# A change to a kernel

A Trainium2 kernel in raw Bass. Each change is traced through the code before it is run; then its result is given, and at the end why.

## The inputs

From the reference program:

~~~python
D_MODEL = 1024
BATCH = 1
SEQ = 256
DEPTH = 2
GLA_HEADS = 4
GLA_DK = 64
GLA_DV = 128
GLA_KEY = GLA_HEADS * GLA_DK
GLA_VAL = GLA_HEADS * GLA_DV
GATE_RANK = 16
GATE_NORMALIZER = 16.0
CHUNK = 64
CONV_CH = 512
CONV_WIDTH = 31
MIX_WIDTH = GLA_VAL + CONV_CH
IN_COLS = 2 * GLA_KEY + 2 * GLA_VAL + GATE_RANK + 2 * CONV_CH
D_FF = 2816
N_EXPERTS = 8
TOP_K = 2
N_DENSE = (DEPTH + 1) // 2
N_MOE = DEPTH // 2
EPS = 1e-6
kernel_name = "hybrid_gla_conformer_moe_trunk"
_drawn_inputs = setup_inputs
def setup_inputs(seed: int = 0) -> dict:
    key = jax.random.key(seed)
    ks = jax.random.split(key, 24)
    f32 = jnp.float32
    nrm = lambda k, s, sc: jax.random.normal(k, s, f32) * sc
    D = D_MODEL
    return {
        "x": jax.random.normal(ks[0], (BATCH, SEQ, D), f32),
        "ln1_w": 1.0 + nrm(ks[1], (DEPTH, D), 0.02),
        "w_in": nrm(ks[2], (DEPTH, D, IN_COLS), D ** -0.5),
        "w_gate_up": nrm(ks[3], (DEPTH, GATE_RANK, GLA_KEY), GATE_RANK ** -0.5),
        "b_gate": nrm(ks[4], (DEPTH, GLA_KEY), 0.1),
        "gla_norm_w": 1.0 + nrm(ks[5], (DEPTH, GLA_DV), 0.02),
        "conv_w": nrm(ks[6], (DEPTH, CONV_WIDTH, CONV_CH), CONV_WIDTH ** -0.5),
        "conv_b": nrm(ks[7], (DEPTH, CONV_CH), 0.02),
        "cn_w": 1.0 + nrm(ks[8], (DEPTH, CONV_CH), 0.02),
        "cn_b": nrm(ks[9], (DEPTH, CONV_CH), 0.02),
        "w_out": nrm(ks[10], (DEPTH, MIX_WIDTH, D), MIX_WIDTH ** -0.5),
        "ln2_w": 1.0 + nrm(ks[11], (DEPTH, D), 0.02),
        "wd_gate": nrm(ks[12], (N_DENSE, D, D_FF), D ** -0.5),
        "wd_up": nrm(ks[13], (N_DENSE, D, D_FF), D ** -0.5),
        "wd_down": nrm(ks[14], (N_DENSE, D_FF, D), D_FF ** -0.5),
        "w_router": nrm(ks[15], (N_MOE, D, N_EXPERTS), D ** -0.5),
        "we_gate": nrm(ks[16], (N_MOE, N_EXPERTS, D, D_FF), D ** -0.5),
        "we_up": nrm(ks[17], (N_MOE, N_EXPERTS, D, D_FF), D ** -0.5),
        "we_down": nrm(ks[18], (N_MOE, N_EXPERTS, D_FF, D), D_FF ** -0.5),
        "final_norm_w": 1.0 + nrm(ks[19], (D,), 0.02),
    }
def setup_inputs(seed=0):
    import zlib
    import numpy as np
    out = dict(_drawn_inputs(seed))
    spreads = {}
    factors = {}
    for name, (base, spread) in spreads.items():
        noise = np.random.default_rng([zlib.crc32(name.encode()), seed]).standard_normal(out[name].shape)
        drawn = base * np.exp(spread * noise) if base else spread * noise
        out[name] = __import__('jax').numpy.asarray(drawn.astype(out[name].dtype))
    for name, factor in factors.items():
        out[name] = (out[name] * factor).astype(out[name].dtype)
    return out
~~~

## The kernel

This version passes the check below. Parts that the changes do not touch are left out, as marked.

~~~python
from contextlib import ExitStack
import concourse.bass as bass
from concourse import mybir
F32 = mybir.dt.float32
F32R = mybir.dt.float32r
I32 = mybir.dt.int32
U8 = mybir.dt.uint8
ALU = mybir.AluOpType
ACT = mybir.ActivationFunctionType
AX = mybir.AxisListType.X
P = 128
UNIT = 2048
# ... lines 13 to 17 left out
def trunk(nc, x, ln1_w, w_in, w_gate_up, b_gate, gla_norm_w, conv_w, conv_b, cn_w, cn_b, w_out,
          ln2_w, wd_gate, wd_up, wd_down, w_router, we_gate, we_up, we_down, final_norm_w, out):
    _, T, D = x.shape
    L, _, IN_COLS = w_in.shape
    RANK, KEY = w_gate_up.shape[1:]
    DV = gla_norm_w.shape[1]
    TAPS, CH = conv_w.shape[1:]
    VAL = w_out.shape[1] - CH
    HEADS = VAL // DV
# ... lines 27 to 29 left out
    TT, KD, CT, KT = T // P, D // P, CH // P, KEY // P
# ... lines 31 to 35 left out
    IN_AT = {"Q": 0, "K": KEY, "CA0": OFF_CA, "CB0": OFF_CB, "CA1": OFF_CA + 256, "CB1": OFF_CB + 256,
# ... lines 37 to 40 left out
    N_IN, N_OUT = len(IN_AT), w_out.shape[1] // 256
# ... lines 42 to 75 left out
    with ctx:
        def sem(name):
            return ctx.enter_context(nc.semaphore(name))
        def on(stack):
            return lambda name, shape, dt=F32: stack.enter_context(nc.sbuf_tensor(name, shape, dt))
# ... lines 81 to 87 left out
        t_hi = sb("t_hi", [P, KD, T], F32R)
        t_lo = sb("t_lo", [P, KD, T], F32R)
        lnw = sb("lnw", [P, D])
        ident = sb("ident", [P, P])
        ones = sb("ones", [P, P])
# ... lines 93 to 100 left out
        eps = sb("eps", [P, 1])
# ... lines 102 to 135 left out
        cu = sm("cu", [P, CT, PAD + T])
        c_sq = cu[:].rearrange("p c t -> p (c t)")[:, 0:CT * T]
        acc = sm("acc", [P, CT, T])
        c_rms = cum[:, 0, :]
        gr_t = Difs[0:RANK, 1, 0, :]
        cgate = acc[:, 2:4, :]
        diag = sm("diag", [P, DIAGS, P])
        o_ss = sm("o_ss", [P, TT * HEADS])
# ... lines 144 to 156 left out
        xs_hi, y_hi = (t_hi[:].rearrange("p a b -> p (a b)")[:, D * k:D * (k + 1)] for k in range(2))
        xs_lo, y_lo = (t_lo[:].rearrange("p a b -> p (a b)")[:, D * k:D * (k + 1)] for k in range(2))
# ... lines 159 to 173 left out
        before = se("before", [P, P])
# ... lines 175 to 177 left out
        WBS = ctx.enter_context(nc.psum_tensor("WBS", [P, 4, 512], F32))
        WB = [WBS[:, i, :] for i in range(4)]
        raw_ready = [sem(f"raw_ready{i}") for i in range(RAW)]
        x_ready = [sem(f"x_ready{t}") for t in range(TT)]
        first_lnw_ready = sem("first_lnw_ready")
        rows_ready, lnw_ready = sem("rows_ready"), sem("lnw_ready")
        small_ready = sem("small_ready")
        hi_ready, lo_ready, unit_used = sem("hi_ready"), sem("lo_ready"), sem("unit_used")
        pool_step, consts_ready, turned_rows, params_ready = sem("pool_step"), sem("consts_ready"), sem("turned_rows"), sem("params_ready")
        small_hi, small_lo, router_ready = sem("small_hi"), sem("small_lo"), sem("router_ready")
        squared, rooted, inverted, normed = sem("squared"), sem("rooted"), sem("inverted"), sem("normed")
        h_turned, t_hi_ready, t_lo_ready = sem("h_turned"), sem("t_hi_ready"), sem("t_lo_ready")
        tile_done = sem("tile_done")
        added = sem("added")
        half_done, half_added, x_turned, xT_ready = sem("half_done"), sem("half_added"), sem("x_turned"), sem("xT_ready")
        gr_done, gr_copied, logit_done = (sem(s) for s in ("gr_done", "gr_copied", "logit_done"))
        cgate_ready, cu_ready, pads_ready = (sem(s) for s in ("cgate_ready", "cu_ready", "pads_ready"))
        diag_ready, diag_used = sem("diag_ready"), sem("diag_used")
        conv_step = [sem(f"conv_step{c}") for c in range(CT)]
        gate_abs, gate_exp, gate_ln, gate_min, gate_sub, cum_ready = (sem(s) for s in ("gate_abs", "gate_exp", "gate_ln", "gate_min", "gate_sub", "cum_ready"))
        qk_ready, v_ready = sem("qk_ready"), sem("v_ready")
        dif_ready, decay_ready, qkE_ready, level_done, level_read = (sem(s) for s in (
            "dif_ready", "decay_ready", "qkE_ready", "level_done", "level_read"))
# ... lines 201 to 208 stand in the diff
        d_turned = sem("d_turned")
        logits_done, route_step, lead_exp, choice_ready, places_done, meta_ready, lead_ready = (sem(s) for s in (
            "logits_done", "route_step", "lead_exp", "choice_ready", "places_done", "meta_ready", "lead_ready"))
        cur_ready, sel_ready, gathered, xs_hi_ready, xs_lo_ready = (sem(s) for s in (
            "cur_ready", "sel_ready", "gathered", "xs_hi_ready", "xs_lo_ready"))
        picked_ready = sem("picked_ready")
        egate_ready, eact_ready, eT_done, eT_hi_ready, eT_lo_ready = (sem(s) for s in (
            "egate_ready", "eact_ready", "eT_done", "eT_hi_ready", "eT_lo_ready"))
        y_hi_ready, y_lo_ready, scattered, quad_added, selT_done, selT_ready = (sem(s) for s in (
            "y_hi_ready", "y_lo_ready", "scattered", "quad_added", "selT_done", "selT_ready"))
        out_stored = sem("out_stored")
        h_stored, rows_ready_at, xg_ready, xg_turned = sem("h_stored"), sem("rows_ready_at"), sem("xg_ready"), sem("xg_turned")
        rows_taken = sem("rows_taken")
# ... lines 222 to 225 left out
        zeros_stored, y_stored, y_loaded, y_summed, dest_ready = (sem(s) for s in (
            "zeros_stored", "y_stored", "y_loaded", "y_summed", "dest_ready"))
        block = ctx.enter_context(nc.Block())
        LEVELS = [P, 64, 32, 16, 8, 4, 2, 1, 0]
        COARSE, FINE = 3, 6
        COARSE_READS = [2, 4, 8]
        PV_BG, PV_CB, PV_CW, PV_CBB, PV_GN = 0, KT, KT + CT, KT + 2 * CT, KT + 3 * CT
        BY_VECTOR = 19
        EARLY = 18
        DVE_CONV = [(c, w) for w in range(EARLY) for c in (0, 1)]
        for w in range(max(TAPS - EARLY, BY_VECTOR)):
            DVE_CONV += [(c, w + EARLY) for c in (0, 1) if w + EARLY < TAPS] + [(2, w)] * (w < BY_VECTOR)
        PE_CONV = [(3, w) for w in range(TAPS)] + [(2, w) for w in range(BY_VECTOR, TAPS)]
        STEPS = [TAPS, TAPS, BY_VECTOR + 1, 1]
        IN_BANK = {"V0": 0, "V1": 3, "CA0": 1, "CB0": 2, "CA1": 1, "CB1": 2, "G0": 0, "G1": 1}
        TURN_BANKS = [[0, 1, 1, 2], [0, 1, 1, 3], [0, 1, 1, 2], [0, 1, 2, 3]]
        def in_bank(name):
            return YB[:, 2 + "QK".index(name), :] if name in "QK" else WB[IN_BANK[name]]
        def turn_bank(j, q):
            return WB[TURN_BANKS[j][q]]
        def o_banks(k):
            return WBS[:, k:k + 2, :].rearrange("p a c -> p (a c)")
        def slot_use(n):
            return n % RAW, n // RAW + 1
        def hi_slot(n):
            return (n - MOE0) % (RING if n < MOE0 else MOE_RING)
        def hi_before(n):
            return n - (RING if n < MOE0 + MOE_RING else MOE_RING)
# ... lines 254 to 257 left out
        def _(sp):
            def small(l):
                sp.dma_start(gr_raw[:, l], w_in[l, :, OFF_R:OFF_R + RANK].rearrange("(k p) c -> p k c", p=P)).then_inc(small_ready, 16)
                sp.dma_start(tap_rows[0:TAPS * CT, l, :], conv_w[l].rearrange("w (c p) -> (w c) p", p=P)).then_inc(rows_ready, 16)
                for src, at0, k in ((b_gate, PV_BG, KT), (conv_b, PV_CB, CT), (cn_w, PV_CW, CT), (cn_b, PV_CBB, CT), (gla_norm_w, PV_GN, 1)):
# ... lines 263 to 273 left out
            def load_mixer(l):
# ... lines 275 to 283 left out
                for i, j in enumerate([0, 1, 2, 3]):
                    load(BASE[l] + N_IN + i, w_out[l, 256 * j:256 * (j + 1), :].rearrange("(k p) n -> p k n", p=P), 2)
# ... lines 286 to 325 left out
        def _(pool):
# ... lines 327 to 334 left out
            step(pool.memset(eps[:], EPS))
            step(pool.memset(ones[:], 1.0))
# ... lines 337 to 409 left out
        def _(act):
            def hi(n, item=None):
# ... lines 412 to 419 left out
                act.activation(w_hi[:, hi_slot(n), :], raw[slot][:], ACT.Copy).then_inc(hi_ready, 1)
# ... lines 421 to 424 left out
            def square(j, t, unread=None):
                act.activation(h[:, t, :] if unread is None else unread, X[:, t, :], ACT.Square, accum_out=ss[:, t:t + 1]).then_inc(squared, 1)
                act.wait_ge(squared, TT * j + t + 1)
                act.activation(rstd[:, t:t + 1], ss[:, t:t + 1], ACT.Sqrt, scale=1.0 / D, bias=eps[:]).then_inc(rooted, 1)
            def turned(j, t):
                for g in range(2):
                    q = 2 * t + g
                    act.wait_ge(h_turned, 4 * j + q + 1)
                    act.activation(t_hi[:, 4 * g:4 * g + 4, P * t:P * (t + 1)], turn_bank(j, q).rearrange("p (k t) -> p k t", k=4),
                                   ACT.Copy).then_inc(t_hi_ready, 1)
# ... lines 435 to 442 left out
            def mixer(l):
                b = BASE[l]
                def decays(n):
                    Dif = Difs[:, n % 2]
                    act.wait_ge(dif_ready, 8 * l + n + 1)
                    if n == 0:
                        act.activation(Dif[:, :, 0:P], Dif[:, :, 0:P], ACT.Exp, scale=1.0 / 16.0)
                        act.activation(Dif[:, :, P:T], cum[:, :, P:T], ACT.Exp, scale=1.0 / 16.0).then_inc(decay_ready, 1)
                    else:
                        act.activation(Dif, Dif, ACT.Exp, scale=1.0 / 16.0).then_inc(decay_ready, 1)
                def v_half(g):
                    after_unit(number_of(l, f"V{g}"))
                    act.activation(v[:, :, 256 * g:256 * (g + 1)], in_bank(f"V{g}").rearrange("p (t c) -> p t c", t=TT),
                                   ACT.Copy).then_inc(v_ready, 1)
                def coarse(n):
# ... lines 458 to 461 left out
                    for r in range(2):
                        bank = YB[:, 2 * (n % 2) + r, :]
                        if n == 0:
                            act.activation(attx[:, r].rearrange("p a i -> p (a i)"), bank[:, 0:2 * P], ACT.Copy).then_inc(coarse_read, 1)
                            continue
                        for p0 in range(0, P, 2 * s):
                            act.activation(att[p0:p0 + s, r, :, p0 + s:p0 + 2 * s],
                                           bank.rearrange("p (a i) -> p a i", i=P)[p0:p0 + s, :, p0 + s:p0 + 2 * s],
                                           ACT.Copy).then_inc(coarse_read, 1)
                def conv_gate(g):
# ... lines 472 to 474 left out
                    if g == 0 and l:
                        act.wait_ge(c_silu, CT * l)
# ... lines 477 to 479 left out
                def diagonals(count):
                    for c, w in PE_CONV[made[0]:made[0] + count]:
# ... lines 482 to 484 left out
                        act.activation(diag[:, made[0] % DIAGS, :], ident[:], ACT.Copy, scale=taps[:, l, w, c:c + 1]).then_inc(diag_ready, 1)
# ... lines 486 to 492 left out
                for k in range(KT):
                    act.activation(Difs[:, 0, k, :], YB[:, 1, T * k:T * (k + 1)], ACT.Abs,
                                   bias=pv[:, l, PV_BG + k:PV_BG + k + 1]).then_inc(gate_abs, 1)
                act.wait_ge(gate_abs, KT * (l + 1))
                act.activation(Difs[:, 0], Difs[:, 0], ACT.Exp, scale=-1.0).then_inc(gate_exp, 1)
                act.wait_ge(gate_exp, l + 1)
                act.activation(Difs[:, 0], Difs[:, 0], ACT.Ln, bias=1.0).then_inc(gate_ln, 1)
# ... lines 500 to 508 left out
                act.activation(qk[:, 1].rearrange("p k t -> p (k t)"), in_bank("Q"), ACT.Copy, scale=DK ** -0.5).then_inc(qk_ready, 1)
                after_unit(number_of(l, "K"))
                act.activation(qk[:, 0].rearrange("p k t -> p (k t)"), in_bank("K"), ACT.Copy).then_inc(qk_ready, 1)
# ... lines 512 to 534 left out
                preload(ACT.Silu)
                act.wait_ge(level_done, 9 * l + 7)
                for g in range(2):
                    after_unit(number_of(l, f"G{g}"))
                    act.activation(og[:, 512 * g:512 * (g + 1)], in_bank(f"G{g}"), ACT.Silu).then_inc(og_ready, 1)
                diagonals(13)
                act.wait_ge(o_done, l + 1)
                act.activation(o_sq, o_banks(0), ACT.Square).then_inc(o_squared, 1)
                preload(ACT.Sqrt)
                diagonals(4)
                act.wait_ge(o_summed, l + 1)
                act.activation(o_ss[:], o_ss[:], ACT.Sqrt, scale=1.0 / DV, bias=eps[:]).then_inc(o_rooted, 1)
                diagonals(len(PE_CONV))
                act.wait_ge(o_turned, l + 1)
                act.activation(t_hi[:, 0:HEADS, :].rearrange("p h t -> p (h t)"), o_banks(0), ACT.Copy,
                               scale=pv[:, l, PV_GN:PV_GN + 1]).then_inc(mix_hi, 1)
# ... lines 551 to 569 stand in the diff
            act.wait_ge(x_ready[0], 16)
            square(0, 0)
            turned(0, 0)
            act.wait_ge(x_ready[1], 16)
            square(0, 1)
            hi(0)
            turned(0, 1)
            act.wait_ge(small_ready, 16 * (L + 2))
            for l in range(L):
                act.activation(gr_hi[:, l], gr_raw[:, l], ACT.Copy).then_inc(small_hi, 1)
# ... lines 580 to 586 left out
            def dense_gate(c, n):
# ... lines 588 to 590 left out
                act.activation(dg[:], WB[c % 2][:], ACT.Silu).then_inc(dgate_ready, 1)
            def dense_turn(c, n_free):
# ... lines 593 to 598 left out
                act.activation(dT_hi[:, c % 2].rearrange("p f t -> p (f t)"), YB[:, 0, :] if c == 0 else dact[:], ACT.Copy).then_inc(dT_hi_ready, 1)
# ... lines 600 to 616 left out
            preload(ACT.Sqrt)
# ... lines 618 to 623 left out
            for g in range(2):
                act.wait_ge(gathered, g + 1)
                act.activation(xs_hi[:, 4 * g:4 * g + 4, :], YB[:, 2 + g, :].rearrange("p (k j) -> p k j", k=4), ACT.Copy).then_inc(
                    [xs_half_ready, xs_hi_ready][g], 1)
            def xs_half(g, count):
                act.wait_ge(xg_turned, count)
                act.activation(xs_hi[:, 4 * g:4 * g + 4, :], WB[2 * g].rearrange("p (k j) -> p k j", k=4), ACT.Copy).then_inc(
                    [xs_half_ready, xs_hi_ready][g], 1)
            def y_part():
                act.activation(y_hi, YB[:, 0:2, :].rearrange("p a c -> p (a c)"), ACT.Copy, scale=slot_gate[:]).then_inc(y_hi_ready, 1)
            def expert(i, prev, stored=True):
                preload(ACT.Silu)
                for u in range(N_FF):
                    if u >= 2:
                        hi(MOE0 + u, i)
                    if u == 2 and prev is not None:
                        act.wait_ge(unit_used, i * N_FF + MOE0)
                        if stored:
                            if prev >= 2:
                                act.wait_ge(y_stored, 16 * (prev - 1))
                            act.activation(h[:, prev % 2, :], YB[:, 0:2, :].rearrange("p a c -> p (a c)"), ACT.Copy,
                                           scale=slot_gate[:]).then_inc(y_hi_ready, 1)
                        else:
                            y_part()
                    for c in range(EC):
                        if TURN[c] + 2 == u:
                            act.wait_ge(eT_done, i * EC + (c + 1))
                            w = 4 if c < EC - 1 else 2
                            act.activation(eT_hi[:, 0:w, :], YB[:, 3, 0:P * w].rearrange("p (f t) -> p f t", f=w), ACT.Copy).then_inc(eT_hi_ready, 1)
                        if GATE_END[c] + 2 == u:
# ... lines 654 to 656 left out
                            act.activation(eg[:, 0:w], WB[c % 2][:, 0:w], ACT.Silu).then_inc(egate_ready, 1)
# ... lines 658 to 675 left out
            for half in range(2):
# ... lines 677 to 680 left out
                act.activation(y_hi[:, HALF * half:HALF * (half + 1)], YB[:, half, :], ACT.Copy, scale=slot_gate[:]).then_inc(end_hi, 1)
# ... lines 682 to 687 left out
            act.activation(h[:, 1, HALF:], h[:, 1, HALF:], ACT.Copy, scale=rstd[:, 1:2]).then_inc(normed, 1)
        @block.vector
        def _(dve):
            def lo(n, item=None):
# ... lines 692 to 696 left out
                dve.tensor_tensor(w_lo[slot][:], raw[slot][:], w_hi[:, hi_slot(n), :].bitcast(F32), ALU.subtract).then_inc(lo_ready, 1)
            def normalize(j, t):
                m = TT * j + t + 1
                dve.wait_ge(rooted, m)
                dve.reciprocal(rstd[:, t:t + 1], rstd[:, t:t + 1]).then_inc(inverted, 1)
# ... lines 702 to 704 left out
                dve.scalar_tensor_tensor(out=h[:, t, :], in0=X[:, t, :], scalar=rstd[:, t:t + 1], in1=lnw[:],
                                         op0=ALU.mult, op1=ALU.mult).then_inc(normed, 1)
            def turned(j, t):
                for g in range(2):
# ... lines 709 to 711 left out
                    dve.tensor_tensor(t_lo[dst], turn_bank(j, q).rearrange("p (k t) -> p k t", k=4), t_hi[dst].bitcast(F32),
                                      ALU.subtract).then_inc(t_lo_ready, 1)
            def residual(t):
                dve.tensor_tensor(X[:, t, :], X[:, t, :], YB[:, 2 * t:2 * t + 2, :].rearrange("p a c -> p (a c)"),
                                  ALU.add).then_inc(added, 1)
# ... lines 717 to 727 left out
            def mixer(l):
                b = BASE[l]
                def conv_input(g):
                    dve.wait_ge(cgate_ready, 2 * l + g + 1)
                    dve.wait_ge(pads_ready, 3 * (l + 1))
                    dve.tensor_tensor(cu[:, 2 * g:2 * g + 2, PAD:], cgate, in_bank(f"CA{g}").rearrange("p (c t) -> p c t", c=2),
                                      ALU.mult).then_inc(cu_ready, 1)
                done = [0]
                def conv(count):
                    for c, w in DVE_CONV[done[0]:done[0] + count]:
                        if w == 0:
                            dve.wait_ge(cu_ready, 2 * l + c // 2 + 1)
                            dve.tensor_scalar(acc[:, c, :], cu[:, c, 0:T], taps[:, l, 0, c:c + 1],
                                              pv[:, l, PV_CB + c:PV_CB + c + 1], ALU.mult, ALU.add).then_inc(conv_step[c], 1)
                        else:
                            dve.wait_ge(conv_step[c], STEPS[c] * l + w)
                            dve.scalar_tensor_tensor(out=acc[:, c, :], in0=cu[:, c, w:w + T], scalar=taps[:, l, w, c:c + 1],
                                                     in1=acc[:, c, :], op0=ALU.mult, op1=ALU.add).then_inc(conv_step[c], 1)
                    done[0] += count
                def differences(n):
# ... lines 748 to 753 left out
                    if s == P:
                        dve.tensor_tensor(Dif[:, :, 0:P], cum[:, :, P - 1:P].broadcast_to([P, KT, P]), cum[:, :, 0:P],
                                          ALU.subtract).then_inc(dif_ready, 1)
# ... lines 757 to 762 left out
                    dve.tensor_tensor(dst[:, :, s:], blocks[:, :, s:], ref, ALU.subtract).then_inc(dif_ready, 1)
                def halves(a, step, s):
                    return bass.AP(a.tensor, a.offset, [list(a.ap[0]), [step + s, 2], [2 * s, KT * T // (2 * s)], [1, s]])
                def decayed(n):
# ... lines 767 to 772 left out
                    dve.tensor_tensor(halves(qkE[n % 2], KT * T, s), halves(qk[:], KT * T, s), halves(Difs[:, n % 2], 0, s),
                                      ALU.mult).then_inc(qkE_ready, 1)
# ... lines 775 to 787 left out
                if l == 0:
# ... lines 789 to 792 left out
                    dve.tensor_tensor(rt[:], rt_raw[:], YB[:, 2, ln_at:ln_at + KD].unsqueeze(2).broadcast_to([P, KD, NE]),
                                      ALU.mult).then_inc(router_ready, 1)
                    dve.tensor_copy(pv[:].rearrange("p l c -> p (l c)"),
                                    YB[:, 2, L * TAPS * CT:L * (TAPS * CT + NPV)]).then_inc(params_ready, 1)
# ... lines 797 to 807 left out
                for k in range(KT):
                    ins = dve.tensor_scalar(cum[:, k, :], YB[:, 1, T * k:T * (k + 1)], pv[:, l, PV_BG + k:PV_BG + k + 1], 0.0,
                                            ALU.add, ALU.min)
# ... lines 811 to 813 left out
                dve.tensor_tensor(cum[:], cum[:], Difs[:, 0], ALU.subtract).then_inc(gate_sub, 1)
# ... lines 815 to 817 left out
                for k in range(KT):
                    for t in range(TT):
                        c = cum[:, k, P * t:P * (t + 1)]
                        ins = dve.tensor_tensor_scan(c, ones[:], c, 0.0, ALU.mult, ALU.add)
# ... lines 822 to 868 left out
                dve.tensor_reduce(o_ss[:], o_sq.rearrange("p (a c) -> p a c", c=DV), AX, ALU.add).then_inc(o_summed, 1)
                conv(4)
                dve.wait_ge(o_rooted, l + 1)
                dve.reciprocal(o_ss[:], o_ss[:]).then_inc(o_inverted, 1)
                dve.wait_ge(o_inverted, l + 1)
                dve.wait_ge(og_ready, 2 * (l + 1))
                for t in range(TT):
                    for hd in range(HEADS):
                        a = HEADS * t + hd
                        gate = og.rearrange("p (g t c) -> p g t c", g=2, t=TT)[:, hd // 2, t, DV * (hd % 2):DV * (hd % 2 + 1)]
                        ins = dve.scalar_tensor_tensor(out=o_sq[:, DV * a:DV * (a + 1)], in0=WB[t][:, DV * hd:DV * (hd + 1)],
                                                       scalar=o_ss[:, a:a + 1], in1=gate, op0=ALU.mult, op1=ALU.mult)
                ins.then_inc(o_gated, 1)
                conv(6)
                dve.wait_ge(mix_hi, l + 1)
                dve.scalar_tensor_tensor(out=t_lo[:, 0:HEADS, :].rearrange("p h t -> p (h t)"),
                                         in0=o_banks(0), scalar=pv[:, l, PV_GN:PV_GN + 1],
                                         in1=t_hi[:, 0:HEADS, :].rearrange("p h t -> p (h t)").bitcast(F32),
                                         op0=ALU.mult, op1=ALU.subtract).then_inc(mix_lo, 1)
                conv(len(DVE_CONV))
# ... lines 889 to 909 stand in the diff
            normalize(0, 1)
            lo(0)
            turned(0, 1)
            dve.wait_ge(small_hi, L)
            for l in range(L):
                dve.tensor_tensor(gr_lo[:, l], gr_raw[:, l], gr_hi[:, l].bitcast(F32), ALU.subtract).then_inc(small_lo, 1)
            lo(1)
            mixer(0)
            d0 = DENSE0
            seam(1, DENSE0 - 1)
            lo(d0 + 2)
            def dense_act(c, n):
# ... lines 922 to 925 left out
                dve.tensor_tensor(dact[:], dg[:], WB[2 + c % 2][:], ALU.mult).then_inc(dact_ready, 1)
            def dense_turn(c):
                dve.wait_ge(dT_hi_ready, c + 1)
                dve.tensor_tensor(dT_lo[:, c % 2].rearrange("p f t -> p (f t)"), YB[:, 0, :] if c == 0 else dact[:],
                                  dT_hi[:, c % 2].rearrange("p f t -> p (f t)").bitcast(F32), ALU.subtract).then_inc(dT_lo_ready, 1)
# ... lines 931 to 955 left out
            for half in range(2):
# ... lines 957 to 961 left out
                dve.tensor_tensor(part, part, YB[:, 2 + half, :], ALU.add).then_inc([half_added, added][half], 1)
# ... lines 963 to 975 left out
            def each(col):
                return col.broadcast_to(list(wide))
# ... lines 978 to 982 left out
            def largest(values, k, onehot):
                step(dve.tensor_reduce(top[:, :, k], values, AX, ALU.max))
                step(dve.tensor_tensor(eq, values, each(top[:, :, k:k + 1]), ALU.is_equal))
                step(dve.tensor_tensor(score, eq, prefer, ALU.mult))
# ... lines 987 to 989 left out
            step(dve.scalar_tensor_tensor(out=l2, in0=first, scalar=NEG, in1=lg, op0=ALU.mult, op1=ALU.add))
            largest(l2, 1, second)
            dve.tensor_tensor(chosen, first, second, ALU.add).then_inc(choice_ready, 1)
            step(dve.tensor_tensor(lead[:, :, 5], top[:, :, 1], top[:, :, 0], ALU.subtract))
            dve.tensor_tensor(lead[:, :, 0], lead[:, :, 5], rstd[:], ALU.mult).then_inc(lead_ready, 1)
            dve.wait_ge(consts_ready, 6 + EXTRA)
            dve.wait_ge(places_done, 1)
            step(dve.scalar_tensor_tensor(out=place, in0=YB[:, 1, 0:TT * NE].rearrange("p (t e) -> p t e", t=TT), scalar=1.0,
                                          in1=chosen, op0=ALU.add, op1=ALU.mult))
            step(dve.tensor_scalar(place, place, -1.0, None, ALU.add))
# ... lines 1000 to 1002 left out
            step(dve.tensor_scalar(score, second, float(T), 1.0, ALU.mult, ALU.add))
# ... lines 1004 to 1038 left out
            def y_part(count):
                dve.wait_ge(y_hi_ready, count)
                dve.scalar_tensor_tensor(out=y_lo, in0=YB[:, 0:2, :].rearrange("p a c -> p (a c)"), scalar=slot_gate[:],
                                         in1=y_hi.bitcast(F32), op0=ALU.mult, op1=ALU.subtract).then_inc(y_lo_ready, 1)
            def xs_part(count):
                for g, ready in enumerate((xs_half_ready, xs_hi_ready)):
                    half = slice(4 * g, 4 * g + 4)
                    dve.wait_ge(ready, count)
                    dve.tensor_tensor(xs_lo[:, half, :], WB[2 * g].rearrange("p (k j) -> p k j", k=4),
                                      xs_hi[:, half, :].bitcast(F32), ALU.subtract).then_inc([xs_lo_half_ready, xs_lo_ready][g], 1)
            def add_quad(r, count, bank):
# ... lines 1050 to 1053 left out
                dve.tensor_tensor(dst, dst, bank, ALU.add).then_inc(quad_added, 1)
            for g, ready in enumerate((xs_half_ready, xs_hi_ready)):
                half = slice(4 * g, 4 * g + 4)
                dve.wait_ge(ready, 1)
                dve.tensor_tensor(xs_lo[:, half, :], YB[:, 2 + g, :].rearrange("p (k j) -> p k j", k=4),
                                  xs_hi[:, half, :].bitcast(F32), ALU.subtract).then_inc([xs_lo_half_ready, xs_lo_ready][g], 1)
# ... lines 1060 to 1075 left out
            def tables():
# ... lines 1077 to 1092 left out
                dve.tensor_scalar(meta[:, 0:1], rank[:, 0:1, NE - 1], float(NE - 1), None, ALU.add).then_inc(meta_ready, 1)
            def expert(i, prev, stored=True):
                for u in range(N_FF):
# ... lines 1096 to 1106 left out
                    for c in range(EC):
                        if TURN[c] + 2 == u:
                            dve.wait_ge(eT_hi_ready, i * EC + (c + 1))
                            w = 4 if c < EC - 1 else 2
                            dve.tensor_tensor(eT_lo[:, 0:w, :], YB[:, 3, 0:P * w].rearrange("p (f t) -> p f t", f=w),
                                              eT_hi[:, 0:w, :].bitcast(F32), ALU.subtract).then_inc(eT_lo_ready, 1)
                        if UP_END[c] + 2 == u:
# ... lines 1114 to 1116 left out
                            dve.tensor_tensor(eact[:, 0:w], eg[:, 0:w], WB[2 + c % 2][:, 0:w], ALU.mult).then_inc(eact_ready, 1)
# ... lines 1118 to 1140 left out
            for half in range(2):
                cols = slice(HALF * half, HALF * (half + 1))
                dve.wait_ge(end_hi, half + 1)
                dve.scalar_tensor_tensor(out=y_lo[:, cols], in0=YB[:, half, :], scalar=slot_gate[:], in1=y_hi[:, cols].bitcast(F32),
                                         op0=ALU.mult, op1=ALU.subtract).then_inc(end_lo, 1)
            for n, r in enumerate((0, 1, 2, 3)):
# ... lines 1147 to 1149 left out
                dve.tensor_tensor(dst, dst, WB[r], ALU.add).then_inc(quad_added, 1)
            dve.wait_ge(quad_added, last * 4 + 5)
            dve.tensor_tensor(h[:, 1, HALF:], X[:, 1, HALF:], lnw[:, HALF:], ALU.mult).then_inc(end_scaled, 1)
            normalize(4, 0)
            dve.wait_ge(rooted, 5 * TT)
            dve.reciprocal(rstd[:, 1:2], rstd[:, 1:2]).then_inc(inverted, 1)
            dve.wait_ge(inverted, 5 * TT)
            dve.scalar_tensor_tensor(out=h[:, 1, 0:HALF], in0=X[:, 1, 0:HALF], scalar=rstd[:, 1:2], in1=lnw[:, 0:HALF],
                                     op0=ALU.mult, op1=ALU.mult).then_inc(normed, 1)
        @block.tensor
        def _(pe):
# ... lines 1161 to 1168 left out
            def channels_unit(n, bank, between=None):
                hi, lo = (w.rearrange("p (k c) -> p k c", k=KD) for w in unit(n))
                for f in range(2):
                    dst = bank[:, T * f:T * (f + 1)]
                    if f and between is not None:
                        between()
                    for k in range(KD):
                        cols = slice(P * f, P * (f + 1))
                        pe.matmul(dst, lo[:, k, cols], t_hi[:, k, :], start=(k == 0), stop=False)
                        pe.matmul(dst, hi[:, k, cols], t_hi[:, k, :], start=False, stop=False)
                        ins = pe.matmul(dst, hi[:, k, cols], t_lo[:, k, :], start=False, stop=(k == KD - 1))
                ins.then_inc(unit_used, 1)
            def narrow(dst, small_hi_part, small_lo_part, j):
                for k in range(KD):
                    if k in (0, 4):
                        turned(j, 2 + k // 4)
                    pe.matmul(dst, small_lo_part[:, k, :], t_hi[:, k, :], start=(k == 0), stop=False)
                    pe.matmul(dst, small_hi_part[:, k, :], t_hi[:, k, :], start=False, stop=False)
                    ins = pe.matmul(dst, small_hi_part[:, k, :], t_lo[:, k, :], start=False, stop=(k == KD - 1))
                return ins
            def tokens_half(n, bank, t, j=None):
                hi, lo = (w.rearrange("p (k c) -> p k c", k=KD) for w in unit(n))
                dst = bank[:, 256 * t:256 * (t + 1)]
                for k in range(KD):
                    tok = slice(P * t, P * (t + 1))
                    if j is not None and k in (0, 4):
                        turned(j, 2 * t + k // 4)
                    pe.matmul(dst, t_hi[:, k, tok], hi[:, k, :], start=(k == 0), stop=False)
                    pe.matmul(dst, t_hi[:, k, tok], lo[:, k, :], start=False, stop=False)
                    ins = pe.matmul(dst, t_lo[:, k, tok], hi[:, k, :], start=False, stop=(k == KD - 1))
# ... lines 1199 to 1203 left out
            def down_half(n, a_hi, a_lo, k0, t, first=False, last=False, between=None):
                hi, lo = (w.rearrange("p (k c) -> p k c", k=2) for w in unit(n))
                tok = slice(P * t, P * (t + 1))
                for k in range(2):
                    if k and between is not None:
                        between()
                    for a, w, s, e in ((a_hi, hi, True, False), (a_hi, lo, False, False), (a_lo, hi, False, True)):
                        for half in range(2):
                            ins = pe.matmul(YB[:, 2 * t + half, :], a[:, k0 + k, tok], w[:, k, HALF * half:HALF * (half + 1)],
# ... lines 1213 to 1215 left out
                elif last:
                    ins.then_inc(tile_done, 1)
            def down_unit(n, a_hi, a_lo, k0, first, between=None):
                hi, lo = (w.rearrange("p (k c) -> p k c", k=2) for w in unit(n))
                for k in range(2):
                    for t in range(TT):
                        tok = slice(P * t, P * (t + 1))
                        if between is not None and (k, t) == (1, 0):
                            between()
                        for a, w, s in ((a_hi, hi, True), (a_hi, lo, False), (a_lo, hi, False)):
                            for half in range(2):
                                ins = pe.matmul(YB[:, 2 * t + half, :], a[:, k0 + k, tok], w[:, k, HALF * half:HALF * (half + 1)],
                                                start=(first and k == 0 and s), stop=False)
                ins.then_inc(unit_used, 1)
            def last_two(j, n, parts):
                for i, (a_hi, a_lo, k0) in enumerate(parts):
# ... lines 1232 to 1241 stand in the diff
                    return
                for i, (a_hi, a_lo, k0) in enumerate(parts):
                    down_half(n + i, a_hi, a_lo, k0, 1, last=(i == 1), between=(lambda: turn_h(j, 0)) if i else None)
            def down_last(n, a_hi, a_lo, k0):
                hi, lo = (w.rearrange("p (k c) -> p k c", k=2) for w in unit(n))
                for half in range(2):
                    for k in range(2):
                        for a, w in ((a_hi, hi), (a_hi, lo), (a_lo, hi)):
                            ins = pe.matmul(YB[:, 2 + half, :], a[:, k0 + k, P:T], w[:, k, HALF * half:HALF * (half + 1)],
                                            start=False, stop=(k == 1 and a is a_lo))
# ... lines 1252 to 1274 left out
            def mixer(l):
# ... lines 1276 to 1288 left out
                def conv(count):
                    for c, w in PE_CONV[done[0]:done[0] + count]:
                        m = len(PE_CONV) * l + done[0]
                        bank = WB[3][:, 0:T] if c == 3 else WB[3][:, T:2 * T]
# ... lines 1293 to 1296 left out
                def level(n):
# ... lines 1298 to 1304 left out
                    elif n >= 2:
                        pe.wait_ge(level_read, 2 * (FINE * l + n - 1 - COARSE))
                    if n == 0:
                        pairs = [(hp, hp, slice(0, P), slice(P, T)) for hp in range(2)]
                    else:
                        pairs = [(2 * t + hp, hp, slice(P * t, P * (t + 1)), slice(P * t, P * (t + 1))) for t in range(TT) for hp in range(2)]
                    for place, hp, js, is_ in pairs:
                        for r in range(2):
                            rows = slice(DK * r, DK * (r + 1))
# ... lines 1314 to 1331 left out
                channels("CA0", between=gate_logits)
# ... lines 1333 to 1368 left out
                for hd in range(HEADS):
                    hp, r = divmod(hd, 2)
                    vs = slice(DV * hd, DV * (hd + 1))
                    pe.matmul(WB[0][:, vs], att[:, r, hp, :], v[:, 0, vs], start=True, stop=True)
                    pe.matmul(WB[1][:, vs], attx[:, r, hp, :], v[:, 0, vs], start=True, stop=False)
                    ins = pe.matmul(WB[1][:, vs], att[:, r, 2 + hp, :], v[:, 1, vs], start=False, stop=True)
                ins.then_inc(o_done, 1)
                conv(16)
                pe.wait_ge(o_gated, l + 1)
                for hd in range(HEADS):
                    for t in range(TT):
                        a = HEADS * t + hd
                        c0 = T * (hd % 2) + P * t
                        ins = pe.transpose(WB[hd // 2][:, c0:c0 + P], o_sq[:, DV * a:DV * (a + 1)], ident[:])
                ins.then_inc(o_turned, 1)
# ... lines 1384 to 1401 stand in the diff
                for l in range(L):
                    n = TAPS * CT
                    pe.transpose(YB[:, 2, n * l:n * (l + 1)], tap_rows[0:n, l, :], ident[0:n, 0:n]).then_inc(turned_rows, 1)
                m = L * NPV + KD
                pe.transpose(YB[:, 2, L * n:L * n + m], pv_rows[0:m, :], ident[0:m, 0:m]).then_inc(turned_rows, 1)
            pe.wait_ge(pool_step, 2)
            mixer(0)
            n = DENSE0
            tokens_half(n, WB[0], 0, 1)
            tokens_half(n + 1, WB[2], 0)
            turn_h(1, 1)
            tokens_half(n, WB[0], 1, 1)
            tokens_half(n + 1, WB[2], 1)
            n += 2
            for c in range(1, CHUNKS):
                if c >= 2:
                    pe.wait_ge(dact_ready, c - 1)
                channels_unit(n, WB[c % 2])
# ... lines 1420 to 1427 left out
                channels_unit(n + 1, WB[2 + c % 2])
                n += 2
                if c < CHUNKS - 1:
                    pe.wait_ge(dT_hi_ready, c)
                    pe.wait_ge(dT_lo_ready, c)
                    down_unit(n, dT_hi[:, (c - 1) % 2], dT_lo[:, (c - 1) % 2], 0, c == 1)
# ... lines 1434 to 1442 left out
            def unread(count):
                hi, _ = unit(MOE0, 0)
                for _ in range(count):
                    pe.matmul(WB[0], hi[:, 0:P], hi[:, 0:512], start=True, stop=True)
# ... lines 1447 to 1458 left out
            pe.matmul(YB[:, 1, NE:2 * NE], ones[:], ch[:, 0, :], start=False, stop=True).then_inc(places_done, 1)
            pe.matmul(WB[2][:, 0:NE], ones[:], ch[:, 0, :], start=True, stop=False)
            pe.matmul(WB[2][:, 0:NE], ones[:], ch[:, 1, :], start=False, stop=True).then_inc(counts_done, 1)
            unread(2)
            def gather(g, bank):
                for k in range(4):
                    cs = slice(P * (4 * g + k), P * (4 * g + k + 1))
# ... lines 1466 to 1468 left out
            def scatter(r, bank):
                t, half = divmod(r, 2)
                cs = slice(HALF * half, HALF * (half + 1))
                tok = slice(P * t, P * (t + 1))
                pe.matmul(bank, selT[:, tok], y_hi[:, cs], start=True, stop=False)
                pe.matmul(bank, selT[:, tok], y_lo[:, cs], start=False, stop=True).then_inc(scattered, 1)
# ... lines 1475 to 1482 left out
            pick(WB[1])
            def expert(i, prev, stored=True):
                for u, (what, c, part) in enumerate(plan):
# ... lines 1486 to 1489 left out
                    if what != "down":
# ... lines 1491 to 1493 left out
                        bank = WB[(0 if what == "gate" else 2) + c % 2][:, 0:width]
# ... lines 1495 to 1575 left out
~~~

## The check

Each version is built for the chip and then run in the instruction-level simulator with its race detector on. The run must end, and the outputs must be finite and agree with the reference within bounds. A version can fail by a data race, a semaphore race, a deadlock, NaN or inf, wrong values, a read of memory that it has not written, or a refusal by the build. The simulator fills memory that was never written with NaN and refuses most reads of bytes that still belong to an earlier tile. The race detector takes semaphore waits and drains, with what follows from them, as order. Queue order serves between TensorE's matmuls and transposes, except in the row-tile case below; on another engine it does not order a compute instruction's write after an earlier compute instruction's read, whatever the distance. It also counts as data races, when nothing orders them, two engines on one PSUM bank and 32-partition quadrant, reads included; two matmuls from different row tiles of one tiling mode into one bank and quadrant; and two Pool instructions in which different Q7 cores both read or both write the same 16 partitions, the cores being counted from each operand's start partition. A wait on an engine's compute instruction covers its earlier compute instructions. Most reads of SBUF or PSUM bytes last written under another tensor's name are refused, padding included.

## Change 1, to the kernel above

~~~diff
--- before.py
+++ after.py
@@ -201,8 +201,8 @@
         coarse_read = sem("coarse_read")
         o_done, o_squared, o_summed, o_rooted, o_inverted, og_ready, o_gated, o_turned, mix_hi, mix_lo = (sem(s) for s in (
             "o_done", "o_squared", "o_summed", "o_rooted", "o_inverted", "og_ready", "o_gated", "o_turned", "mix_hi", "mix_lo"))
-        c_summed, c_centred, c_squared, c_varied, c_rooted, c_inverted, c_scaled, c_silu, c_hi, c_lo = (sem(s) for s in (
-            "c_summed", "c_centred", "c_squared", "c_varied", "c_rooted", "c_inverted", "c_scaled", "c_silu", "c_hi", "c_lo"))
+        c_paired, c_summed, c_centred, c_squared, c_sq_paired, c_varied, c_rooted, c_inverted, c_scaled, c_silu, c_hi, c_lo = (sem(s) for s in (
+            "c_paired", "c_summed", "c_centred", "c_squared", "c_sq_paired", "c_varied", "c_rooted", "c_inverted", "c_scaled", "c_silu", "c_hi", "c_lo"))
         dgate_ready, dact_ready, dT_hi_ready, dT_lo_ready = (sem(s) for s in ("dgate_ready", "dact_ready", "dT_hi_ready", "dT_lo_ready"))
         counts_done, xs_half_ready, xs_lo_half_ready = sem("counts_done"), sem("xs_half_ready"), sem("xs_lo_half_ready")
         y_half_done, end_hi, end_lo, end_scaled, end_root = (sem(s) for s in ("y_half_done", "end_hi", "end_lo", "end_scaled", "end_root"))
@@ -551,19 +551,22 @@
                 act.wait_ge(diag_used, len(PE_CONV) * (l + 1))
                 act.activation(acc[:, 3, :], WB[3][:, 0:T], ACT.Identity, bias=pv[:, l, PV_CB + 3:PV_CB + 4]).then_inc(conv_step[3], 1)
                 hi(b + N_MIX)
-                act.wait_ge(c_centred, l + 1)
-                act.activation(c_sq, acc[:].rearrange("p c t -> p (c t)"), ACT.Square).then_inc(c_squared, 1)
-                act.wait_ge(c_varied, l + 1)
-                act.activation(c_rms, WB[2][:, T:2 * T], ACT.Sqrt, scale=1.0 / CH, bias=eps[:]).then_inc(c_rooted, 1)
+                by_tile = [c_sq.rearrange("p (c t) -> p c t", c=CT)[:, :, P * t:P * (t + 1)] for t in range(TT)]
+                for t in range(TT):
+                    act.wait_ge(c_centred, TT * l + t + 1)
+                    act.activation(by_tile[t], acc[:, :, P * t:P * (t + 1)], ACT.Square).then_inc(c_squared, 1)
+                for t in range(TT):
+                    tok = slice(P * t, P * (t + 1))
+                    act.wait_ge(c_varied, TT * l + t + 1)
+                    act.activation(c_rms[:, tok], WB[2][:, T + P * t:T + P * (t + 1)], ACT.Sqrt, scale=1.0 / CH, bias=eps[:]).then_inc(c_rooted, 1)
                 preload(ACT.Silu)
-                for j in range(2):
-                    act.wait_ge(c_scaled, 2 * l + j + 1)
-                    for c in (2 * j, 2 * j + 1):
-                        act.activation(c_sq.rearrange("p (c t) -> p c t", c=CT)[:, c, :], acc[:, c, :], ACT.Silu,
+                for t in range(TT):
+                    act.wait_ge(c_scaled, TT * l + t + 1)
+                    for c in range(CT):
+                        act.activation(by_tile[t][:, c, :], acc[:, c, P * t:P * (t + 1)], ACT.Silu,
                                        scale=pv[:, l, PV_CW + c:PV_CW + c + 1], bias=pv[:, l, PV_CBB + c:PV_CBB + c + 1]).then_inc(c_silu, 1)
-                    act.wait_ge(c_silu, CT * l + 2 * (j + 1))
-                    act.activation(t_hi[:, HEADS + 2 * j:HEADS + 2 * j + 2, :], c_sq.rearrange("p (c t) -> p c t", c=CT)[:, 2 * j:2 * j + 2, :],
-                                   ACT.Copy).then_inc(c_hi, 1)
+                    act.wait_ge(c_silu, CT * (TT * l + t + 1))
+                    act.activation(t_hi[:, HEADS:HEADS + CT, P * t:P * (t + 1)], by_tile[t], ACT.Copy).then_inc(c_hi, 1)
                 hi(b + N_MIX + 1)
             act.wait_ge(pool_step, 3)
             preload(ACT.Sqrt)
@@ -889,21 +892,33 @@
                 dve.wait_ge(conv_step[3], l + 1)
                 dve.wait_ge(conv_step[2], (BY_VECTOR + 1) * l + BY_VECTOR)
                 dve.tensor_tensor(acc[:, 2, :], acc[:, 2, :], WB[3][:, T:2 * T], ALU.add).then_inc(conv_step[2], 1)
+                for c in range(CT):
+                    dve.wait_ge(conv_step[c], STEPS[c] * (l + 1))
+                by_tile = [c_sq.rearrange("p (c t) -> p c t", c=CT)[:, :, P * t:P * (t + 1)] for t in range(TT)]
+                for t in range(TT):
+                    tok = slice(P * t, P * (t + 1))
+                    dve.tensor_tensor(by_tile[t][:, 0:2], acc[:, 0:2, tok], acc[:, 2:4, tok], ALU.add).then_inc(c_paired, 1)
+                for t in range(TT):
+                    tok = slice(P * t, P * (t + 1))
+                    dve.wait_ge(c_summed, TT * l + t + 1)
+                    dve.scalar_tensor_tensor(out=acc[:, :, tok], in0=WB[2][:, tok].unsqueeze(1).broadcast_to([P, CT, P]), scalar=-1.0 / CH,
+                                             in1=acc[:, :, tok], op0=ALU.mult, op1=ALU.add).then_inc(c_centred, 1)
+                for t in range(TT):
+                    dve.wait_ge(c_squared, TT * l + t + 1)
+                    dve.tensor_tensor(by_tile[t][:, 0:2], by_tile[t][:, 0:2], by_tile[t][:, 2:4], ALU.add).then_inc(c_sq_paired, 1)
+                for t in range(TT):
+                    tok = slice(P * t, P * (t + 1))
+                    dve.wait_ge(c_rooted, TT * l + t + 1)
+                    dve.reciprocal(c_rms[:, tok], c_rms[:, tok]).then_inc(c_inverted, 1)
+                    dve.wait_ge(c_inverted, TT * l + t + 1)
+                    dve.tensor_tensor(acc[:, :, tok], acc[:, :, tok], c_rms[:, tok].unsqueeze(1).broadcast_to([P, CT, P]),
+                                      ALU.mult).then_inc(c_scaled, 1)
                 lo(b + N_MIX)
-                dve.wait_ge(c_summed, l + 1)
-                dve.scalar_tensor_tensor(out=acc[:], in0=WB[2][:, 0:T].unsqueeze(1).broadcast_to([P, CT, T]), scalar=-1.0 / CH,
-                                         in1=acc[:], op0=ALU.mult, op1=ALU.add).then_inc(c_centred, 1)
-                dve.wait_ge(c_rooted, l + 1)
-                dve.reciprocal(c_rms, c_rms).then_inc(c_inverted, 1)
-                dve.wait_ge(c_inverted, l + 1)
-                for j in range(2):
-                    dve.tensor_tensor(acc[:, 2 * j:2 * j + 2, :], acc[:, 2 * j:2 * j + 2, :], c_rms.unsqueeze(1).broadcast_to([P, 2, T]),
-                                      ALU.mult).then_inc(c_scaled, 1)
-                for j in range(2):
-                    chans = slice(HEADS + 2 * j, HEADS + 2 * j + 2)
-                    dve.wait_ge(c_hi, 2 * l + j + 1)
-                    dve.tensor_tensor(t_lo[:, chans, :], c_sq.rearrange("p (c t) -> p c t", c=CT)[:, 2 * j:2 * j + 2, :],
-                                      t_hi[:, chans, :].bitcast(F32), ALU.subtract).then_inc(c_lo, 1)
+                for t in range(TT):
+                    tok = slice(P * t, P * (t + 1))
+                    dve.wait_ge(c_hi, TT * l + t + 1)
+                    dve.tensor_tensor(t_lo[:, HEADS:HEADS + CT, tok], by_tile[t], t_hi[:, HEADS:HEADS + CT, tok].bitcast(F32),
+                                      ALU.subtract).then_inc(c_lo, 1)
                 lo(b + N_MIX + 1)
             normalize(0, 0)
             turned(0, 0)
@@ -1232,10 +1247,13 @@
                     if j == 2:
                         pe.wait_ge(dT_hi_ready, CHUNKS - 1 + i)
                         pe.wait_ge(dT_lo_ready, CHUNKS - 1 + i)
-                    else:
-                        pe.wait_ge(c_hi, 2 * (j // 2) + 1 + i)
-                        pe.wait_ge(c_lo, 2 * (j // 2) + 1 + i)
+                    elif i == 0:
+                        pe.wait_ge(c_hi, TT * (j // 2) + 1)
+                        pe.wait_ge(c_lo, TT * (j // 2) + 1)
                     down_half(n + i, a_hi, a_lo, k0, 0, last=(i == 1))
+                if j != 2:
+                    pe.wait_ge(c_hi, TT * (j // 2) + 2)
+                    pe.wait_ge(c_lo, TT * (j // 2) + 2)
                 if j == 3:
                     down_half(n, *parts[0], 1, between=lambda: turn_x(0, range(2)))
                     down_last(n + 1, *parts[1])
@@ -1384,18 +1402,24 @@
                 conv(len(PE_CONV))
                 pe.wait_ge(mix_hi, l + 1)
                 pe.wait_ge(mix_lo, l + 1)
-                def channel_sums():
-                    for c in range(CT):
-                        pe.wait_ge(conv_step[c], STEPS[c] * (l + 1))
-                    for c in range(CT):
-                        ins = pe.matmul(WB[2][:, 0:T], ones[:], acc[:, c, :], start=(c == 0), stop=(c == CT - 1))
+                def channel_sums(t):
+                    pe.wait_ge(c_paired, TT * l + t + 1)
+                    for c in range(2):
+                        ins = pe.matmul(WB[2][:, P * t:P * (t + 1)], ones[:], c_sq[:, T * c + P * t:T * c + P * (t + 1)],
+                                        start=(c == 0), stop=(c == 1))
                     ins.then_inc(c_summed, 1)
-                down_unit(b + N_IN, t_hi, t_lo, 0, True, between=channel_sums)
-                pe.wait_ge(c_squared, l + 1)
-                for c in range(CT):
-                    ins = pe.matmul(WB[2][:, T:2 * T], ones[:], c_sq[:, T * c:T * (c + 1)], start=(c == 0), stop=(c == CT - 1))
-                ins.then_inc(c_varied, 1)
-                down_unit(b + N_IN + 1, t_hi, t_lo, 2, False)
+                def square_sums(t):
+                    pe.wait_ge(c_sq_paired, TT * l + t + 1)
+                    for c in range(2):
+                        ins = pe.matmul(WB[2][:, T + P * t:T + P * (t + 1)], ones[:], c_sq[:, T * c + P * t:T * c + P * (t + 1)],
+                                        start=(c == 0), stop=(c == 1))
+                    ins.then_inc(c_varied, 1)
+                def both_sums():
+                    channel_sums(0)
+                    channel_sums(1)
+                down_unit(b + N_IN, t_hi, t_lo, 0, True, between=both_sums)
+                square_sums(0)
+                down_unit(b + N_IN + 1, t_hi, t_lo, 2, False, between=lambda: square_sums(1))
                 last_two(2 * l + 1, b + N_IN + 2, [(t_hi, t_lo, HEADS), (t_hi, t_lo, HEADS + 2)])
             def turn_params():
                 pe.wait_ge(rows_ready, 16 * (6 * L + 1))
~~~

### Trace

1. Diff hunks in order.
 - Semaphore list: adds `c_paired` and `c_sq_paired`.
 - ACT: Square, Sqrt, Silu and the hi copy are split by token tile t (128 columns). They touch `c_sq` (the `cu` bytes), `acc`, `c_rms`, `WB[2]` and `t_hi`; `c_squared` and `c_rooted` now rise 2 per layer, `c_silu` 8.
 - DVE: new waits on `conv_step[c]`, pair adds into `c_sq` channels 0:2, centring per tile from `WB[2]`, in-place square pair adds, reciprocal and scaling per tile, `lo(b + N_MIX)` moved later, `c_lo` per tile.
 - PE `last_two`: `c_hi`/`c_lo` waits by tile.
 - PE mixer: `channel_sums(t)` into `WB[2][:, 128t:128t+128]`, `square_sums(t)` into `WB[2][:, 256+128t:...]`, two matmuls each, placed by `between` except for `square_sums(0)`.

2. Are the pair adds legal and may they overwrite `cu`? The output is `by_tile[t][:, 0:2]`, shape [128, 2, 128], the same as `acc[:, 0:2, tok]` and `acc[:, 2:4, tok]`; all start at partition 0. The flat bytes touched are elements 0..511 of `cu`. With taps reading `cu[:, c, w:w + T]` up to w = 30, a row holds at least 286 elements, so channels 0 and 1 cover 0..571. Their readers are DVE conv steps only, since `PE_CONV` names channels 3 and 2. The waits `conv_step[c] >= STEPS[c] * (l + 1)` give 31, 31, 20, 1 for l = 0 and 62, 62, 40, 2 for l = 1. Each count is reached: channel 2 gets 19 steps plus the add. These also complete the writes of `acc`. The new write is sound.

3. Does the ACT Square of tile 0 overwrite something still being read? It writes four channel pieces in flat 0..1023, reaching `cu` channels 2 and 3. PE conv finished before `conv_step[3]` rose, because ACT waited `diag_used`. PE reads of the pair sums for tile 0 finished before `c_summed` = 1, which DVE awaits before `c_centred` = 1, which ACT awaits. Tile 1 uses the other columns and value 2. Layer 1 uses 3 and 4. Ordered.

4. Arithmetic: the old sum was over four channels with ones. The new one adds channel pairs (0,2), (1,3), then sums two. Same total. For squares, `by_tile[t][:, 0:2] + [:, 2:4]` then two matmuls, again the same. The in-place add waits `c_squared >= TT*l + t + 1`, so its inputs are complete.

5. `WB[2]` accumulation bits: `channel_sums(1)` has start on c = 0, which clears the bits of the bank, but group 0 has already ended; the data remain, as the Trainium skill's PSUM page says that only bits are cleared. Both groups are sequential on PE. Values survive the interleaving.

6. `WB[2]` access between engines: can PE write the bank while DVE reads it? PE runs `both_sums`:
 - `channel_sums(0)`: wait `c_paired >= 1`, two matmuls into columns 0:128, `c_summed` = 1.
 - `channel_sums(1)`: wait `c_paired >= 2`, two matmuls into columns 128:256, `c_summed` = 2.
 DVE issues both pair adds (`c_paired` 1, 2), then waits `c_summed >= 1` and reads `WB[2][:, 0:128]` for `c_centred` = 1. The second PE group has no wait on `c_centred`; its only wait is `c_paired >= 2`, an event before the DVE read. DVE's wait of 1 covers only the first PE group. So the DVE read of bank 2 and the PE write of bank 2, both over all four quadrants, are ordered by nothing in either direction. Disjoint columns do not help: the PSUM page of the Trainium skill gives a collision by bank and quadrant whatever the address, and the check counts it. In the removed code one `c_summed` followed all four matmuls, and the next write waited `c_squared`, later than the read. That protection is gone.

7. Could `down_unit` separate them? `between` is called once, at (k, t) == (1, 0), and `both_sums` calls the two functions back to back, so nothing stands between.

8. The square sums: PE `square_sums(0)` waits `c_sq_paired >= 1`. DVE issues that after both centrings, whose completion it covers, so it is clean against the DVE reads. It raises `c_varied` to 1; ACT then reads `WB[2][:, 256:384]` for Sqrt. `square_sums(1)` waits `c_sq_paired >= 2`, which depends on `c_squared` = 2 and not on `c_rooted`. The half unit of matmuls between them is time, not order. ACT's read and PE's write of columns 384:512 in the same bank are unordered too: a second instance.

9. Scaling and Silu: DVE waits `c_rooted >= 1`, coming after both Squares on ACT, so overwriting `acc` tile 0 is ordered with their reads. Silu writes `by_tile[t]` after `c_scaled`, which follows `c_rooted` and `c_varied`, so PE's reads of that tile are done. `c_silu` waits are 4 and 8, then 12 and 16. `conv_gate` in layer 1 still waits `c_silu >= 4`, weaker than the old full layer, but ACT itself has already waited 8 before the last hi copy, so its `acc` reads are complete.

10. `last_two`: j = 1 waits `c_hi`, `c_lo` >= 1 and then 2; j = 3 waits 3 and then 4. Tile 0 matmuls read `t_hi[:, k, 0:128]` only, matching tile-wise production. The counts are met.

11. Could a hang come first? The cycle pair, sum, centre, square, square pair, `square_sums(0)`, `down_unit`, `square_sums(1)` runs forward. The moved `lo(b + N_MIX)` serves the unit after the mixer, which PE needs only later; the out-projection lows precede it on DVE. The bodies of `lo`, `unit` and the Pool pad code are left out; the `c_hi`/`c_lo` totals per layer stay 2. Nothing printed hangs. The new matmuls' operands are plain float32 in SBUF and at most one PSUM input per DVE instruction, so no refusal appears.

12. Weighing: results would be numerically right, and the build should accept it. The certain fault, present on every schedule in the ordering sense, is step 6: PE `channel_sums(1)` against DVE centring of tile 0 in bank 2 of `WBS`, followed by step 8. The forecast is a data race in layer 0, reported as a PSUM bank conflict.

Verdict before the run: it fails with a data race (chance of passing: 4 in 100).

### Result

The version failed with a data race.

~~~text
PsumBankConflict: PSUM bank conflict (core 0): DVE READ(WBS) and the earlier PE WRITE(WBS) both use PSUM bank 6, partitions 0-31, and nothing orders them: the earlier instruction is PE instruction #672 and engine DVE is only synchronized with PE instructions through #670.
Prior Instruction I-6209 :  PE Matmult out=[dt.float32@WBS_set+1152:[[2048, 128], [1, 128]]] in=[dt.float32@cu_set+384:[[1144, 128], [1, 128]], dt.float32@ones_set:[[128, 128], [1, 128]]] start_tensor_calc=False stop_tensor_calc=True tile_size=(128, 128) tile_position=(0, 0)  update:S[c_summed]++1
Current Instruction I-3567 : DVE TensorScalarPtr wait:S[c_summed]>=1 out=[dt.float32@acc_set:[[1024, 128], [256, 4], [1, 128]]] in=[dt.float32@WBS_set+1024:[[2048, 128], [0, 4], [1, 128]], -0.001953125, dt.float32@acc_set:[[1024, 128], [256, 4], [1, 128]]] op0=AluOpType.mult reverse0=False op1=AluOpType.add reverse1=False apply_transpose=False is_tensor_scalar_addr=False is_scalar_tensor_tensor=True is_tensor_tensor_scan=False negate_second_output=False  update:S[c_centred]++1
~~~

## Trying a fix

Step 6 found this: the DVE centring of tile 0, I-3567, waits only `c_summed` >= 1, while I-6209 is the last matmul of `channel_sums(1)`, PE #672, past the covered #670, in bank 6. Step 8's second instance, ACT's Sqrt against `square_sums(1)`, is mended too.

~~~diff
--- before.py
+++ after.py
@@ -901,5 +901,5 @@
                 for t in range(TT):
                     tok = slice(P * t, P * (t + 1))
-                    dve.wait_ge(c_summed, TT * l + t + 1)
+                    dve.wait_ge(c_summed, TT * (l + 1))
                     dve.scalar_tensor_tensor(out=acc[:, :, tok], in0=WB[2][:, tok].unsqueeze(1).broadcast_to([P, CT, P]), scalar=-1.0 / CH,
                                              in1=acc[:, :, tok], op0=ALU.mult, op1=ALU.add).then_inc(c_centred, 1)
@@ -1411,4 +1411,6 @@
                 def square_sums(t):
                     pe.wait_ge(c_sq_paired, TT * l + t + 1)
+                    if t:
+                        pe.wait_ge(c_rooted, TT * l + t)
                     for c in range(2):
                         ins = pe.matmul(WB[2][:, T + P * t:T + P * (t + 1)], ones[:], c_sq[:, T * c + P * t:T * c + P * (t + 1)],
~~~

Both channel sums now finish before either centring reads bank 6, and `square_sums(1)` writes only after the first Sqrt has read it. The counts are 2 and 4 on `c_summed`, 1 and 3 on `c_rooted`. That Sqrt needs only `square_sums(0)`, so no cycle forms. A later user of the bank comes after `c_hi`. The waits on `c_silu`, `c_hi` and `c_lo`, whose meaning the change altered, are the remaining risk. Chance of passing: 85 in 100.

The patched version passed the check.

The run confirms that the patched version passes the check; it was not run on a chip. The patch cures the fault. It gives up centring tile 0 while tile 1 is summed, and holds `square_sums(1)` until the first Sqrt is done. Another bank for tile 1's sums is another place to mend. The `c_rooted` wait, tested only with the other hunk, is not proven needed by a run. That a later user of the bank comes after `c_hi` rests partly on left-out lines.

## Why change 1 failed

The deciding rule is in the Trainium skill's PSUM page and in the stated check: accesses by two engines that nothing orders conflict by bank and 32-partition quadrant, whatever the columns. Before the change, one `c_summed` followed all the sums, and the next write to the bank waited `c_squared`, which comes after the centring read.

A run on a chip would be harmed if the two accesses overlap: the page measured `PSUM_COLLISION` and wrong read data for such a pair.

The trace in hindsight. The forecast was right, and step 6 decided it.

Step 8's second instance follows from the printed lines, but the run stopped earlier, so no run shows it. The patched version orders it with the wait on `c_rooted`.

Step 11 rested partly on the left-out `lo` and `unit` bodies when it found no hang, and step 9 on left-out lines of `conv_gate`. The pass of the patched version, which keeps the change's waits apart from one raised count and one added wait, supports both on the simulator.

To carry over. When a PSUM reduction followed by one semaphore is split into tiles with a count each, check whether the next tile's matmuls write the bank and 32-partition quadrant that the other engine reads after the first count, with no wait that orders the two; disjoint columns do not separate them.
